# A change to a kernel

A Trainium2 kernel in Tile. Each change is traced through the code before it is run; then its result is given, and at the end why.

## The inputs

From the reference program:

~~~python
D_MODEL = 1024
BATCH = 1
SEQ = 512
DEPTH = 2
GRID_W = 64
CTX_LEN = 256
RMS_EPS = 1e-6
N_MOD = 6
SHORT_W = 3
HY_WIDTH = 512
HY_EMB = 33
HY_FF = 64
HY_FAST = 0.3
HY_SLOW = 1.5
HY_TARGET = 1e-2
HY_SHIFT = 0.05
ML_HEADS = 4
ML_HEAD_DIM = 128
ML_WIDTH = ML_HEADS * ML_HEAD_DIM
ML_CHUNK = 64
IN0_COLS = 3 * HY_WIDTH + 4 * ML_WIDTH + 4 * ML_HEADS
MLA_HEADS = 8
MLA_NOPE = 128
MLA_ROPE = 64
MLA_V = 128
MLA_Q_RANK = 384
MLA_KV_RANK = 256
MLA_SCALE = (MLA_NOPE + MLA_ROPE) ** -0.5
ROPE_AXIS = MLA_ROPE // 2
ROPE_BASE = 10000.0
Q_BLOCK = 128
D_FF = 2816
kernel_name = 'hybrid_hyena_mlstm_mla_prefix_dit'
F32 = jnp.float32
~~~

The reference program's inputs, by name, type and shape:

~~~text
x: float32 [1, 512, 1024]
c: float32 [1, 1024]
ctx: float32 [1, 256, 1024]
c_ctx: float32 [1024]
ada_w_0: float32 [1024, 6144]
ada_b_0: float32 [6144]
norm_mix_0: float32 [1024]
norm_ffn_0: float32 [1024]
w_in_0: float32 [1024, 3600]
hy_conv_w: float32 [3, 1536]
hy_conv_b: float32 [1536]
hy_fw1: float32 [33, 64]
hy_fb1: float32 [64]
hy_fw2: float32 [64, 64]
hy_fb2: float32 [64]
hy_fw3: float32 [64, 1024]
hy_freq: float32 [64]
hy_bias: float32 [512]
ml_conv_w: float32 [3, 1024]
ml_gate_b: float32 [16]
ml_norm_g: float32 [512]
w_out_0: float32 [1024, 1024]
ffn_up_0: float32 [1024, 5632]
ffn_conv_w_0: float32 [3, 2816]
ffn_conv_b_0: float32 [2816]
ffn_down_0: float32 [2816, 1024]
ada_w_1: float32 [1024, 6144]
ada_b_1: float32 [6144]
norm_mix_1: float32 [1024]
norm_ffn_1: float32 [1024]
mla_w_down: float32 [1024, 704]
mla_q_norm: float32 [384]
mla_kv_norm: float32 [256]
mla_w_uq: float32 [384, 1536]
mla_w_ukv: float32 [256, 2048]
mla_w_o: float32 [1024, 1024]
ffn_up_1: float32 [1024, 5632]
ffn_conv_w_1: float32 [3, 2816]
ffn_conv_b_1: float32 [2816]
ffn_down_1: float32 [2816, 1024]
final_norm: float32 [1024]
~~~

## The kernel

This version passes the check below. Parts that the changes do not touch are left out, as marked.

~~~python
import math
from contextlib import ExitStack
import concourse.bass as bass
import concourse.tile as tile
from concourse import mybir
from concourse._compat import with_exitstack
F32 = mybir.dt.float32
F32R = mybir.dt.float32r
I32 = mybir.dt.int32
AF = mybir.ActivationFunctionType
ALU = mybir.AluOpType
AX = mybir.AxisListType
PSUM = bass.MemoryType.PSUM
DRAM = bass.MemoryType.DRAM
P = 128
NL, NC, T = 512, 256, 768
D = 1024
KD = D // P
FF = 2816
NF = FF // P
EPS = 1e-6
Q_SCALE = 128 ** -0.5
MLA_SCALE = 192 ** -0.5
MAGIC = 12582912.0
NEG = -1.0e30
ALL = ((0, NL), (NL, NC))
LAT = ((0, NL),)
HALF = ((0, NC), (NC, NC))
CTX = ((NL, NC),)
THIRD = HALF + CTX
VEC = [
# ... lines 32 to 37 left out
VOFF, NV = {}, 0
# ... lines 39 to 41 left out
GROUPS = (8, 8, 6)
NCST = 3 * P + 20
@with_exitstack
def hybrid_kernel(ctx: ExitStack, tc: tile.TileContext, A, out, dbg=None):
    nc = tc.nc
    pe, act, dve, pool, sync = nc.tensor, nc.scalar, nc.vector, nc.gpsimd, nc.sync
    cp = ctx.enter_context(tc.tile_pool(name="cp", bufs=1))
    sp = ctx.enter_context(tc.tile_pool(name="sp", bufs=2))
    wp = ctx.enter_context(tc.tile_pool(name="wp", bufs=2))
    ap = ctx.enter_context(tc.tile_pool(name="ap", bufs=2))
    tp = ctx.enter_context(tc.tile_pool(name="tp", bufs=5))
    sl = ctx.enter_context(tc.tile_pool(name="sl", bufs=1))
    pg = ctx.enter_context(tc.tile_pool(name="pg", bufs=2, space=PSUM))
    pm = ctx.enter_context(tc.tile_pool(name="pm", bufs=3, space=PSUM))
    pa = ctx.enter_context(tc.tile_pool(name="pa", bufs=1, space=PSUM))
    dp = ctx.enter_context(tc.tile_pool(name="dp", bufs=1, space=DRAM))
    count = [0]
    def nm(s):
        count[0] += 1
        return f"{s}_{count[0]}"
    def temp(n=T, dt=F32):
        return tp.tile([P, n], dt, tag="t", name=nm("t"))
    def temp2(n=T, dt=F32):
        return tp.tile([P, n], dt, tag="u", name=nm("u"), bufs=4)
    def slot(i, shape, dt=F32):
        return sl.tile(shape, dt, tag=f"s{i}", name=nm("s"))
    def gtile():
        return pg.tile([P, 1024], F32, tag="g", name=nm("g"))
    def mtile():
        return pm.tile([P, 512], F32, tag="m", name=nm("m"))
    def atile():
        return pa.tile([P, 512], F32, tag="a", name=nm("a"))
    def f32(t):
        return t.bitcast(F32)
    def tt(o, a, b, op):
        return dve.tensor_tensor(o, a, b, op=op)
    def stt(o, a, s, b, op0, op1):
        return dve.scalar_tensor_tensor(o, a, s, b, op0=op0, op1=op1)
    def split(h, l, src, eng=dve):
        act.copy(h, src)
        eng.tensor_tensor(l, src, f32(h), op=ALU.subtract)
    def mm3(o, s, m, start, stop):
        pe.matmul(o, s[0], m[0], start=start, stop=False)
        pe.matmul(o, s[0], m[1], start=False, stop=False)
        pe.matmul(o, s[1], m[0], start=False, stop=stop)
    def load_w(src, n, raw=None, eng=dve, hold=None):
        if raw is None:
            raw = wp.tile([P, 1024], F32, tag="raw", name=nm("raw"))
            sync.dma_start(raw[:, :n], src)
        if hold:
            h, l = (slot(i, [P, 1024], F32R) for i in hold)
        else:
            h = wp.tile([P, 1024], F32R, tag="wh", name=nm("wh"))
            l = wp.tile([P, 1024], F32R, tag="wl", name=nm("wl"))
        split(h[:, :n], l[:, :n], raw[:, :n], eng)
        return h, l
    def load_wk(src, nk, eng=dve, hold=None):
        h, l = load_w(src.rearrange("p k m -> p (k m)"), nk * P, eng=eng, hold=hold)
        return tuple(t[:, : nk * P].rearrange("p (k m) -> p k m", m=P) for t in (h, l))
    def gemm(ps, w, mv, rng, k0=0, ks=None, first=True, last=True):
        ks = range(len(mv)) if ks is None else ks
        for k in ks:
            for i, (a, b) in enumerate(((0, 0), (0, 1), (1, 0))):
                for r, (lo, n) in enumerate(rng):
                    pe.matmul(
                        ps[r][:, :n] if type(ps) is list else ps[:, lo:lo + n], w[a][:, k - k0, :], mv[k][b][:, lo:lo + n],
                        start=first and k == ks[0] and i == 0,
                        stop=last and k == ks[-1] and i == 2,
                    )
    def gemm_pair(ps0, w0, ps1, w1, mv, rng):
        n = len(mv)
        for k in range(n):
            for ps, w in ((ps0, w0), (ps1, w1)):
                gemm(ps, w, mv, rng, ks=[k], first=k == 0, last=k == n - 1)
    if dbg:
        dbg(nc, 'constants')
    vecs = cp.tile([P, NV], F32, name="vecs")
    sync.dma_start(vecs, A["vecs"])
    cT = cp.tile([P, KD, 2], F32, name="cT")
    sync.dma_start(cT, A["cT"])
    def vec(name):
        o, c = VOFF[name]
        return vecs[:, o:o + c]
    hs_z = [ap.tile([P, 512], F32, tag="acc", name=nm("acc"))[:, :n] for _, n in ALL]
    hs_w3 = slot(21, [P, 1536])
    sync.dma_start(hs_w3[:33, 1024:1088], A["fw1"])
    for z, (lo, n) in zip(hs_z, ALL):
        sync.dma_start(z[:33, :], A["zT"][:, lo:lo + n])
    sync.dma_start(hs_w3[:64, 1088:1152], A["fw2"])
# ... lines 131 to 134 left out
    cst = cp.tile([P, NCST], F32, name="cst")
    sync.dma_start(cst, A["cst"][:, :NCST])
    ident, tri = cst[:, 0:P], (cst[:, P:2 * P], cst[:, 2 * P:3 * P])
    grp = cst[0:64, 3 * P + 2:3 * P + 18]
    identR = cp.tile([P, P], F32R, name="identR")
    dve.tensor_copy(identR, ident)
    ones = cp.tile([P, 2], F32, name="ones")
    dve.memset(ones, 1.0)
    x = []
    def load_x(slots):
        for i in range(len(slots)):
            s = slot(slots[i], [P, 2, T])
            k = len(x)
            sync.dma_start(s, A["xT"][:, k:k + 2, :])
            x.extend([s[:, 0, :], s[:, 1, :]])
    if dbg:
        dbg(nc, 'norms')
    def rsqrt(y, ms, t):
        dve.tensor_single_scalar(y.bitcast(I32), ms.bitcast(I32), 1, op=ALU.logical_shift_right)
        dve.tensor_scalar(y.bitcast(I32), y.bitcast(I32), -1.0, float(0x5F3759DF), op0=ALU.mult, op1=ALU.add)
        for _ in range(3):
            tt(t, y, y, ALU.mult)
            stt(t, t, -0.5, ms, ALU.mult, ALU.mult)
            stt(y, t, 1.5, y, ALU.add, ALU.mult)
    def part(acc, lo, n):
        if type(acc) is not list:
            return acc[:, lo:lo + n]
        c = int(lo >= NL)
        return acc[c][:, lo - NL * c:lo - NL * c + n]
    def norm_acc(acc, xa, first, eng=dve):
        if first:
            act.activation(acc, xa, AF.Square)
        else:
            sq = temp()[:, :xa.shape[1]]
            act.activation(sq, xa, AF.Square)
            eng.tensor_tensor(acc, acc, sq, op=ALU.add)
    def norm_scale(acc, n, dim, mid=None):
        nt = n // P
        ps = mtile()
        for i in range(nt):
            pe.matmul(ps[:, i:i + 1], acc[:, i * P:(i + 1) * P], ones[:, 0:1], start=True, stop=True)
        ms = sp.tile([P, 6], F32, tag="n1", name=nm("ms"))[:, :nt]
        y = sp.tile([P, 6], F32, tag="n2", name=nm("y"))[:, :nt]
        t = sp.tile([P, 6], F32, tag="n3", name=nm("nt"))[:, :nt]
        dve.tensor_scalar(ms, ps[:, :nt], 1.0 / dim, EPS, op0=ALU.mult, op1=ALU.add)
        rsqrt(y, ms, t)
        if mid:
            mid()
        g = [mtile() for _ in range((nt + 3) // 4)]
        for i in range(nt):
            o = g[i // 4][:, i % 4 * P:(i % 4 + 1) * P]
            pe.matmul(o, y[:, i:i + 1].to_broadcast([P, P]), ident, start=True, stop=True)
        return g
    def norm_apply(xa, g, a, b, dst, rng, eng=dve):
        n = sum(r[1] for r in rng)
        t = temp()
        for i, (lo, m) in enumerate(rng):
            tt(t[:, lo:lo + m], xa[:, lo:lo + m], g[i][:, :m], ALU.mult)
        f = temp()
        h, l = dst
        for i, (lo, m) in enumerate(rng):
            s = slice(lo, lo + m)
            if b is None:
                act.activation(h[:, s], t[:, s], AF.Copy, scale=a[i])
                stt(l[:, s], t[:, s], a[i], f32(h[:, s]), ALU.mult, ALU.subtract)
            else:
                act.activation(h[:, s], t[:, s], AF.Identity, scale=a[i], bias=b[i])
                pool.tensor_scalar(f[:, s], t[:, s], a[i], b[i], op0=ALU.mult, op1=ALU.add)
        if b is not None:
            eng.tensor_tensor(l[:, :n], f[:, :n], f32(h[:, :n]), op=ALU.subtract)
    if dbg:
        dbg(nc, 'modulation')
    sc = cp.tile([P, KD, 2], F32, name="sc")
    act.activation(sc, cT, AF.Silu)
    mods = [cp.tile([P, 48, 2], F32, name=f"mod{i}") for i in range(2)]
    def ada_store(layer, chunk, ps, nc_):
        bias = vec(f"ada_b_{layer}")[:, 4 * chunk:4 * chunk + 4].unsqueeze(2).to_broadcast([P, 4, nc_])
        o = mods[layer][:, 4 * chunk:4 * chunk + 4, 0:nc_]
        tt(o, ps[:, :4 * nc_].rearrange("p (m c) -> p m c", c=nc_), bias, ALU.add)
    def ada_raw():
        return ap.tile([P, 1024], F32, tag="ada", name=nm("ada"))
    scs = cp.tile([P, KD, 4], F32R, name="scs")
    split(scs[:, :, 0:2], scs[:, :, 2:4], sc)
    comb = cst[0:4, 3 * P:3 * P + 2]
    def ada_pe(layer, ch, fast):
        y = mtile()
        nr = 4 if fast else 2
        for u in range(4):
            n = (4 * ch + u) % 6
            raw = slot(8 + n, [P, 1024]) if n < 4 else ada_raw()
            sync.dma_start(raw, A[f"ada_{layer}"][ch, u])
            w = load_w(None, 1024, raw) if fast else [raw]
            for kk in range(2):
                k = 2 * u + kk
                for i in range(len(w)):
                    pe.matmul(y[0:nr, :], (scs if fast else sc)[:, k, :], w[i][:, kk * 512:(kk + 1) * 512],
                              start=k == 0 and i == 0, stop=k == 7 and i == len(w) - 1)
        ys = slot(4 + ch, [P, 512])
        act.copy(ys[0:nr, :], y[0:nr, :])
        ps = atile()
        for m in range(4):
            pe.matmul(ps[:, 2 * m:2 * m + 2], ys[0:nr, m * P:(m + 1) * P], comb[0:nr, :], start=True, stop=True)
        ada_store(layer, ch, ps, 2)
    fill = []
    def step():
        while fill:
            try:
                next(fill[0])
                return
            except StopIteration:
                fill.pop(0)
    def ada_dve(layer, chunks, nc_):
        for ch in chunks:
            accs = [ap.tile([P, 512], F32, tag="acc", name=nm("acc")) for _ in range(nc_)]
            for u in range(4):
                raw = ada_raw()
                sync.dma_start(raw, A[f"ada_{layer}"][ch, u])
                for kk in range(2):
                    k = 2 * u + kk
                    r = raw[:, kk * 512:(kk + 1) * 512]
                    for c in range(nc_):
                        if k == 0:
                            dve.tensor_scalar(accs[c], r, sc[:, k, c:c + 1], None, op0=ALU.mult)
                        else:
                            stt(accs[c], r, sc[:, k, c:c + 1], accs[c], ALU.mult, ALU.add)
                yield
            ps = atile()
            for m in range(4):
                for c in range(nc_):
                    pe.matmul(ps[:, nc_ * m + c:nc_ * m + c + 1], accs[c][:, m * P:(m + 1) * P], ones[:, 0:1],
                              start=True, stop=True)
            ada_store(layer, ch, ps, nc_)
    def mod_ab(layer, which, gain, n=2):
        m = mods[layer][:, :, 0:n]
        a = cp.tile([P, KD, 2], F32, name=nm("A"))
        o = 3 * which * KD
        stt(a[:, :, 0:n], m[:, o + KD:o + 2 * KD, :], 1.0, vec(gain).unsqueeze(2).to_broadcast([P, KD, n]),
            ALU.add, ALU.mult)
        return a, m[:, o:o + KD, :]
    def gate(layer, which, k, c):
        return mods[layer][:, (2 + 3 * which) * KD + k, c:c + 1]
    def cols(a, k):
        return [a[:, k, c:c + 1] for c in range(a.shape[2])]
    def norm_seg(xs, acc, a, b, dst, seg):
        lo, n = seg
        c = slice(int(lo >= NL), int(lo >= NL) + 1)
        s = slice(lo, lo + n)
        g = norm_scale(part(acc, lo, n), n, D)
        def apply():
            for k in range(KD):
                norm_apply(xs[k][:, s], g, [a[:, k, c]], [b[:, k, c]], [t[:, s] for t in dst[k]], ((0, n),), pool if k % 4 == 3 else dve)
        return apply
    def new_h(slots):
        hh = []
        for i in slots:
            s = slot(i, [P, 2, T], F32R)
            hh.append((s[:, 0, :], s[:, 1, :]))
        return hh
    if dbg:
        dbg(nc, 'hyena filters')
    kd = dp.tile([6, P, 1536], F32, name="kd")
    def sin_layer(w, kdim, b):
        g = gtile()
        for z, (lo, n) in zip(hs_z, ALL):
            pe.matmul(g[:64, lo:lo + n], w, z[:kdim, :], start=True, stop=True)
        a = temp2()[:64]
        k = temp2()[:64]
# ... lines 302 to 304 left out
        dve.tensor_scalar(k, k, -MAGIC, None, op0=ALU.add)
        stt(a, k, -6.28125, a, ALU.mult, ALU.add)
        stt(a, k, -1.9353071795e-3, a, ALU.mult, ALU.add)
        dve.tensor_scalar(a, a, 3.1415925, -3.1415925, op0=ALU.min, op1=ALU.max)
        for z, (lo, n) in zip(hs_z, ALL):
            act.activation(z[:64, :], a[:, lo:lo + n], AF.Sin)
    def filter_mlp():
        sin_layer(hs_w3[:33, 1024:1088], 33, "hy_fb1")
        sin_layer(hs_w3[:64, 1088:1152], 64, "hy_fb2")
    ks, kv = [], []
    def filters(lo, hi):
        for i in range(lo, hi):
            g = gtile()
            for c in range(2):
                pe.matmul(g[:, c * 512:(c + 1) * 512], hs_z[i // 4][:64, i % 4 * P:(i % 4 + 1) * P], hs_w3[:64, c * 512:(c + 1) * 512],
                          start=True, stop=True)
            e = temp2()[:, :512]
            act.activation(e, hs_b[:, 0:512], AF.Exp, scale=vec("tneg")[:, i:i + 1])
            hf, hb = temp2()[:, :512], e
            stt(hf, e, 0.05, g[:, 0:512], ALU.add, ALU.mult)
            stt(hb, e, 0.05, g[:, 512:1024], ALU.add, ALU.mult)
            if i % 3 == 0:
                kv[:] = [slot(12 + 4 * (i // 3) + n, [P, 3, 512], F32R) for n in range(4)]
            s, s2 = [kv[n][:, i % 3, :] for n in (0, 1)], [kv[n][:, i % 3, :] for n in (2, 3)]
            ke, ko = temp2()[:, :512], temp2()[:, :512]
            if i in (0, 4):
                pool.memset(hb[0:1, :], 0.0)
            tt(ke, hf, hb, ALU.add)
            tt(ko, hf, hb, ALU.subtract)
            if i in (0, 4):
                tt(ke[0:1, :], ke[0:1, :], hs_b[0:1, 512:1024], ALU.add)
            for (h_, l_), v_ in ((s, ke), (s2, ko)):
                act.copy(h_, v_)
                pool.tensor_tensor(l_, v_, f32(h_), op=ALU.subtract)
            ks.append((s, s2))
    def filter_spectra():
        for seg in range(2):
            nt = 4 - 2 * seg
            kt = ks[4 * seg:4 * seg + nt]
            for j in range(nt):
                w = load_wk(A["dft_f%d" % seg][j], 2 * nt)
                g = gtile()
                for part in range(2):
                    for t in range(nt):
                        wi = part * nt + t
                        mm3(g[:, part * 512:(part + 1) * 512], (w[0][:, wi, :], w[1][:, wi, :]), kt[t][part],
                            t == 0, t == nt - 1)
                kr, ki = temp2()[:, :512], temp2()[:, :512]
                act.copy(kr, g[:, 0:512])
                act.copy(ki, g[:, 512:1024])
                o = kd[4 * seg + j].rearrange("p (a b) -> p a b", b=512)
                sync.dma_start(o[:, 0, :], kr)
                if j == 0:
                    ny = mtile()
                    for t in range(nt):
                        mm3(ny[0:2, :], (w[0][:, nt + t, 0:2], w[1][:, nt + t, 0:2]), kt[t][0], t == 0, t == nt - 1)
                    kb = temp2()[:, :512]
                    pool.tensor_scalar(kb, kr, 1.0, None, op0=ALU.mult)
                    act.copy(kb[0:1, :], ny[0:1, :])
                    pool.memset(ki[0:1, :], 0.0)
                    kr = kb
                sync.dma_start(o[:, 1, :], ki)
                sync.dma_start(o[:, 2, :], kr)
    filter_mlp()
    acc = temp()
    for i in range(2):
        load_x([2 * i, 2 * i + 1])
        for k in range(4 * i, 4 * i + 4):
            norm_acc(acc, x[k], k == 0)
        ada_pe(0, i, i in (1,))
    ada_pe(0, 2, False)
    g_first = norm_scale(acc, T, D, lambda: ada_pe(0, 3, False))
    filters(0, 4)
    if dbg:
        dbg(nc, 'layer 0: norm, input projection')
    w_first = [load_wk(A["w_in"][j], KD) for j in (8, 4)]
    a, b = mod_ab(0, 0, "norm_mix_0")
    h = new_h(range(4, 12))
    for k in range(KD):
        norm_apply(x[k], g_first, cols(a, k), cols(b, k), h[k], ALL)
    def conv(ps, w, bias, dst, rng):
        for r, (lo, n) in enumerate(rng):
            d, s = dst[:, lo:lo + n], ps[r][:, :n] if type(ps) is list else ps[:, lo:lo + n]
            if bias is None:
                act.activation(d, s, AF.Copy, scale=w[:, 1:2])
            else:
                act.activation(d, s, AF.Identity, scale=w[:, 1:2], bias=bias)
            stt(d[:, 1:], s[:, :n - 1], w[:, 0:1], d[:, 1:], ALU.mult, ALU.add)
            stt(d[:, :n - 1], s[:, 1:], w[:, 2:3], d[:, :n - 1], ALU.mult, ALU.add)
    hcw = vec("hy_conv_w").rearrange("p (j w) -> p j w", w=3)
    hcb = vec("hy_conv_b")
    mcw = vec("ml_conv_w").rearrange("p (j w) -> p j w", w=3)
    x0d = dp.tile([4, P, T], F32, name="x0d")
    yhd = dp.tile([4, P, T], F32, name="yhd")
    sgd = dp.tile([4, P, T], F32, name="sgd")
    win = A["w_in"]
    gs = [slot(i, [P, 2, T]) for i in range(2)]
    fill.append(ada_dve(0, range(4, 10), 2))
    for j in range(4):
        wv, wx = w_first if j == 0 else [load_wk(win[n + j], KD) for n in (8, 4)]
        gv = gtile()
        gx = gtile() if j else [atile(), mtile()]
        if j == 0:
            gemm_pair(gv, wv, gx, wx, h, ALL)
        else:
            gemm(gv, wv, h, ALL)
            gemm(gx, wx, h, ALL)
        vt, xt = (ada_raw() for _ in range(2)) if j == 0 else (temp(), temp())
        vt, xt = vt[:, :T], xt[:, :T]
        conv(gv, hcw[:, 8 + j, :], hcb[:, 8 + j:9 + j], vt, ALL)
        conv(gx, hcw[:, 4 + j, :], hcb[:, 4 + j:5 + j], xt, ALL)
        pool.tensor_tensor(vt, vt, xt, op=ALU.mult)
        for lo, n in ALL:
            m, d = n // 2, gs[j // 2][:, j % 2, :]
            a_, b_ = vt[:, lo:lo + m], vt[:, lo + m:lo + n][:, ::-1]
            pool.tensor_tensor(d[:, lo:lo + m], a_, b_, op=ALU.add)
            pool.tensor_tensor(d[:, lo + m:lo + n], a_, b_, op=ALU.subtract)
        if j == 0:
            filters(4, 6)
# ... lines 424 to 427 left out
    for i in range(6):
        ps = mtile()
        for j in range(4):
            pe.transpose(ps[:, j * P:(j + 1) * P], gs[j // 2][:, j % 2, i * P:(i + 1) * P], ident)
        if i % 3 == 0:
            gh, gl = (slot(n + 10 * (i // 3), [P, 3, 512], F32R) for n in (2, 3))
        o = (gh[:, i % 3, :], gl[:, i % 3, :])
        split(o[0], o[1], ps)
        gT.append(o)
    for j in range(4):
        w = load_wk(win[j], KD)
        g = gtile()
        gemm(g, w, h, ALL)
        t = temp()
        conv(g, hcw[:, j, :], hcb[:, j:j + 1], t, ALL)
        sync.dma_start(x0d[j], t)
        for _ in range(1):
# ... lines 445 to 447 left out
    def load_d(src, n, dst):
        raw = wp.tile([P, 1024], F32, tag="raw", name=nm("raw"))
        sync.dma_start(raw[:, :n], src)
        w = dst[:, 0, :n], dst[:, 1, :n]
        split(*w, raw[:, :n])
        return w
    def load_iv(src):
        return load_d(src, 512, ap.tile([P, 2, 512], F32R, tag="ada", name=nm("ada")))
    def spectrum(seg, j):
# ... lines 457 to 475 left out
        tt(u1, pr, kk[:, 0, :], ALU.mult)
        tt(u3, pr, kk[:, 1, :], ALU.mult)
        tt(u2, pi, kk[:, 1, :], ALU.mult)
        tt(u4, pi, kk[:, 2, :], ALU.mult)
        pool.tensor_tensor(u1, u1, u2, op=ALU.subtract)
        split(yr[:, 0, :], yr[:, 1, :], u1, pool)
        pool.tensor_tensor(u3, u3, u4, op=ALU.add)
        split(yi[:, 0, :], yi[:, 1, :], u3, pool)
        return yr, yi
    def out_gate(hd):
        w = load_wk(win[20 + hd], KD)
        g = gtile()
        gemm(g, w, h, ALL)
        t = temp()
        act.activation(t, g[:, :T], AF.Sigmoid)
        act.activation(t, t, AF.Copy, scale=vec("ml_norm_g")[:, hd:hd + 1])
        sync.dma_start(sgd[hd], t)
    def inverse(j, c, ys, y, iv, w, first, last, half=None):
        for part in range(2):
            d = ys
            if half is not None:
                d = ys[:, (part ^ half) * w:(part ^ half) * w + w]
            mv = tuple(v[:, part * w:(part + 1) * w] for v in iv)
            o = slice(c * P, (c + 1) * P)
            mm3(d, (y[part][:, 0, o], y[part][:, 1, o]), mv, first and part == 0, last and part == 1)
    gw = cp.tile([P, 8, 64], F32, name="gw")
    bb = cp.tile([P, 2, 64], F32, name="bb")
    ga, cm, mprev, rl = (cp.tile([P, 64], F32, name=nm("gv")) for _ in range(4))
    grR = cp.tile([P, 16], F32R, name="grR")
    maskR = cp.tile([P, 2, P], F32R, name="maskR")
    ex = cp.tile([P, 4, 64], F32, name="ex")
    wst, wss, dec, emt = (ex[:, i, :] for i in range(4))
    rrs = slot(1, [P, 2, 512], F32R)
    scr = slot(20, [P, T + 6 * P])
    def gates():
        gg = gtile()
        wg = load_w(A["w_g"], KD * 16)
        gemm(gg[:16, :], [w[:, :KD * 16].rearrange("p (k m) -> p k m", m=16) for w in wg], h, ALL)
        gsb = scr[:, 0:T]
        act.copy(gsb[:16, :], gg[:16, :T])
        yield
        ps = gtile()
        gps = ps[:, :96].rearrange("p (i c) -> p i c", c=16)
        for i in range(6):
            pe.transpose(gps[:, i, :], gsb[:16, i * P:(i + 1) * P], ident[:16, :16])
        ig, fg, e1, e2, s2, lf, amax, rr = (gw[:, i, :] for i in range(8))
        gb = vec("ml_gate_b")
        for o, off in ((ig, 0), (fg, 4)):
            dve.memset(o, 20.0 if off else 0.0)
            v = o.rearrange("p (d s) -> p d s", d=2)[:, :, :24].rearrange("p d (j c) -> p d j c", c=4)
            def bc(b, n):
                return gb[:, b:b + 4].unsqueeze(1).to_broadcast([P, n, 4])
            tt(v[:, 0, 0:2, :], gps[:, 4:6, off:off + 4], bc(off, 2), ALU.add)
            tt(v[:, 0, 2:6, :], gps[:, 0:4, off:off + 4], bc(off, 4), ALU.add)
            tt(v[:, 1, :, :], gps[:, ::-1, 8 + off:12 + off], bc(8 + off, 6), ALU.add)
        dve.tensor_scalar(e1, fg, -1.0, None, op0=ALU.mult)
        tt(e1, e1, fg, ALU.min)
        act.activation(e1, e1, AF.Exp)
        dve.tensor_scalar(e2, e1, 2.0, None, op0=ALU.add)
        dve.reciprocal(e2, e2)
        tt(e1, e1, e2, ALU.mult)
        tt(s2, e1, e1, ALU.mult)
        dve.tensor_scalar(e2, s2, 1.0 / 15, None, op0=ALU.mult)
        for c in (13, 11, 9, 7, 5, 3):
            stt(e2, e2, 1.0 / c, s2, ALU.add, ALU.mult)
        stt(e2, e2, 1.0, e1, ALU.add, ALU.mult)
        dve.tensor_scalar(fg, fg, 0.0, None, op0=ALU.min)
        stt(lf, e2, -2.0, fg, ALU.mult, ALU.add)
        yield
        ps = gtile()
        for d in range(2):
            pe.matmul(ps[:, d * 32:d * 32 + 32], tri[d], lf[:, d * 32:d * 32 + 32], start=True, stop=True)
        pe.matmul(ps[:, 64:128], ones[:, 0:1].to_broadcast([P, P]), lf, start=True, stop=True)
        dve.tensor_copy(bb, ps[:, :128].rearrange("p (a b) -> p a b", b=64))
        tt(ga, ig, bb[:, 0, :], ALU.subtract)
        yield
        ps = gtile()
        pe.transpose(ps[:64, :P], ga, ident)
        aT, cT2 = scr[:64, T:T + P], scr[:64, T + P:T + 2 * P]
        dve.tensor_copy(aT, ps[:64, :P])
        dve.tensor_tensor_scan(cT2[0:32, :], aT[0:32, :], aT[0:32, :], -3.0e38, op0=ALU.max, op1=ALU.max)
        dve.tensor_tensor_scan(cT2[32:64, ::-1], aT[32:64, ::-1], aT[32:64, ::-1], -3.0e38, op0=ALU.max, op1=ALU.max)
        yield
        ps = gtile()
        pe.transpose(ps[:, :64], cT2, ident[:64, :64])
        dve.tensor_copy(cm, ps[:, :64])
        yield
        ps = gtile()
        pe.matmul(ps[:, 0:32], ident[:, P - 1:P].to_broadcast([P, P]), cm[:, 0:32], start=True, stop=True)
        pe.matmul(ps[:, 32:64], ident[:, 0:1].to_broadcast([P, P]), cm[:, 32:64], start=True, stop=True)
        dve.tensor_copy(amax, ps[:, :64])
        dve.memset(mprev, 0.0)
        dve.memset(rl, 0.0)
        def stp(t, j):
            return t.rearrange("p (d s) -> p d s", d=2)[:, :, 4 * j:4 * j + 4]
# ... lines 571 to 576 left out
        ps = gtile()
        pe.transpose(ps[:64, :P], rr, ident)
        hm = scr[:64, T + 2 * P:T + 6 * P]
        sync.dma_start(hm, A["headmask"])
        hm3 = hm.rearrange("p (h t) -> p h t", t=P)
        stt(hm3, hm3, -1.0, ps[:64, :P].unsqueeze(1).to_broadcast([64, 4, P]), ALU.mult, ALU.mult)
        split(rrs[:64, 0, :], rrs[:64, 1, :], hm)
        dve.tensor_copy(grR[:64, :], grp)
        mk = scr[:, 0:2 * P]
        sync.dma_start(mk, A["cst"][:, NCST:])
        dve.tensor_copy(maskR, mk.rearrange("p (d t) -> p d t", d=2))
        tt(ex[:, 0, :], mprev, rr, ALU.subtract)
        tt(ex[:, 1, :], ga, rl, ALU.subtract)
        tt(ex[:, 2, :], mprev, rl, ALU.subtract)
        stt(ex[:, 3, :], bb[:, 0, :], -1.0, rr, ALU.mult, ALU.subtract)
        act.activation(ex, ex, AF.Exp)
        yield
    gate_ = gates()
    yc = [spectrum(1, 0)]
    next(gate_)
    yc.append(spectrum(1, 1))
    out_gate(0)
    next(gate_)
# ... lines 600 to 602 left out
    for c in range(4):
        ys = g0[:, c * NC:(c + 1) * NC]
        for j in range(2):
            inverse(j, c, ys, yc[j], iv[j], NC, j == 0, j == 1)
        xt = temp()[:, :NC]
        sync.dma_start(xt, x0d[c][:, NL:])
        tt(xt, xt, ys, ALU.mult)
        sync.dma_start(yhd[c][:, NL:], xt)
    ysl = [mtile(), mtile(), mtile(), atile()]
    for j in range(4):
        if j < 3:
            yl.append(spectrum(0, j + 1))
            if j < 2:
                out_gate(j + 1)
# ... lines 617 to 621 left out
    for c in range(4):
        t, xt = temp2()[:, :NL], temp()[:, :NL]
        sync.dma_start(xt, x0d[c][:, :NL])
        act.copy(t, ysl[c])
        y = temp2()[:, :NL]
        pool.tensor_tensor(y[:, :NC], t[:, :NC], t[:, NC:], op=ALU.add)
        pool.tensor_tensor(y[:, NC:][:, ::-1], t[:, :NC], t[:, NC:], op=ALU.subtract)
        pool.tensor_tensor(y, y, xt, op=ALU.mult)
        sync.dma_start(yhd[c][:, :NL], y)
    if dbg:
# ... lines 632 to 634 left out
    for u in range(4):
        w = load_w(A["w_v"][u], 1024)
        order = [(kk, i) for kk in range(2) for i in range(6)] if u < 3 else [(kk, i) for i in range(6) for kk in range(2)]
        for kk, i in order:
# ... lines 639 to 644 left out
    for s in range(2):
        v = slot(20 + s, [P, 3, 4, P + 1])
        pool.memset(v[:, :, :, P:], 1.0)
        for i in range(3):
            src = vps[3 * s + i].rearrange("p (h d) -> p h d", d=P)
            if i % 2:
                dve.tensor_copy(v[:, i, :, :P], src)
            else:
                act.copy(v[:, i, :, :P], src)
            V1.append(v[:, i, :, :])
    S = [slot(i, [P, 3, 4, P]) for i in (14, 15)]
    kt = [slot(i, [P, 3, 4, P]) for i in (16, 17)]
    qsl = [slot(i, [P, 2, T]) for i in (2, 3)]
    qs = [qsl[hd // 2][:, hd % 2, :] for hd in range(4)]
    for hd in range(4):
        wq = load_wk(win[12 + hd], KD)
        g = gtile()
        gemm(g, wq, h, ALL)
        t = temp()
        conv(g, mcw[:, hd, :], None, t, ALL)
        act.activation(t, t, AF.Silu)
        act.activation(qs[hd], t, AF.Copy, scale=Q_SCALE)
        for _ in range(2):
            step()
        wk = load_wk(win[16 + hd], KD)
        g = gtile()
        gemm(g, wk, h, ALL)
        t = temp()
        conv(g, mcw[:, 4 + hd, :], None, t, ALL)
        act.activation(t, t, AF.Silu)
        if hd == 3:
# ... lines 676 to 695 left out
    def finish(i):
        hi = hsum[i]
        ss = sp.tile([P, 4], F32, tag="o1", name=nm("ss"))
        y = sp.tile([P, 4], F32, tag="o2", name=nm("oy"))
        t = sp.tile([P, 4], F32, tag="o3", name=nm("ot"))
# ... lines 701 to 706 left out
        def rest():
            ps = mtile()
            for hd in range(4):
                pe.transpose(ps[:, hd * P:(hd + 1) * P], tr[:, hd, :], ident)
            sg = temp()[:, :512].rearrange("p (h d) -> p h d", d=P)
            sync.dma_start(sg, sgd.rearrange("h p t -> p h t")[:, :, i * P:(i + 1) * P])
            tt(hi, sg, ps.rearrange("p (h d) -> p h d", d=P), ALU.mult)
            if i < 4:
                c = slice(i * P, (i + 1) * P)
                split(mixl[0][:, :, c], mixl[1][:, :, c], hi[:, 0:3, :], pool)
                split(mixl[2][:, 0, c], mixl[2][:, 1, c], hi[:, 3, :])
        return rest
    def col(n):
        j, d = divmod(n, 2)
        return j, d, order[d][j], d * 32 + 4 * j
    def weights(n):
# ... lines 723 to 727 left out
        W = Wn[:, n % 2]
# ... lines 729 to 737 left out
    def quad():
        return gtile().rearrange("p (a b) -> p a b", b=512)[:, :, :258].rearrange("p a (c v) -> p a c v", v=129)
    def output(n, pr):
# ... lines 741 to 756 left out
        den = sp.tile([P, 4], F32, tag="den", name=nm("den"))
# ... lines 758 to 780 left out
    def project(w, mv, layer, which, m, rng, acc=None, off=0):
        g = gtile()
        full = {HALF: LAT, THIRD: ALL}.get(rng, rng)
        gemm(g[:, off:], w, mv, tuple((lo - off, n) for lo, n in full))
        for lo, n in full:
            s = slice(lo, lo + n)
            stt(x[m][:, s], g[:, s], gate(layer, which, m, int(lo >= NL)), x[m][:, s], ALU.mult, ALU.add)
            if acc is not None:
                norm_acc(part(acc, lo, n), x[m][:, s], m == 0)
    def passes(src, nk, mv, layer, which, segs, acc, norm):
        for m in range(KD - 2):
            project(load_wk(src(m), nk), mv, layer, which, m, segs, acc)
        w = [load_wk(src(m), nk) for m in (KD - 2, KD - 1)]
        apply = None
        for seg in segs:
            for i in range(2):
                project(w[i], mv, layer, which, KD - 2 + i, (seg,), acc)
            nxt = norm(seg)
            if apply:
                apply()
            apply = nxt
        return apply
# ... lines 803 to 830 left out
    for c in range(4):
        if c % 2 == 0:
            s = ap.tile([P, 2, 2, NC], F32R, tag="ada", name=nm("ada"))
# ... lines 834 to 840 left out
    acc = [ap.tile([P, 512], F32, tag="acc", name=nm("acc")) for _ in ALL]
    a, b = mod_ab(0, 1, "norm_ffn_0")
    hslots = (0, 1, 20, 21, 2, 3, 4, 11)
    def out_ctx(ms):
        for m in ms:
            project(load_wk(A["w_out"][m], KD, dve), mvc, 0, 0, m, CTX, acc, NL)
# ... lines 847 to 909 left out
    def tail_0(src, ng, acts):
        a, b = mod_ab(1, 0, "norm_mix_1")
        bh, bl = (cp.tile([P, KD, 2], F32R, name=nm("b")) for _ in range(2))
# ... lines 913 to 927 left out
    xd = dp.tile([KD, P, NL], F32, name="xd")
# ... lines 929 to 939 left out
    for r, (lo, n) in enumerate(ALL):
        act.copy(gs[:, lo:lo + n], gn[r][:, :n])
    def down(j, lat):
        w = load_wk(wd[j], KD)
        g = gtile()
        r = ((0, 256), (256, 258)) if lat else ((0, NL), (NL, NC + 2))
        gemm([g[:, 0:512], g[:, 512:1024]], w, h1, r)
        wb = sp.tile([P, 2], F32, tag="wb", name=nm("wb"))
        if lat:
            dve.tensor_copy(wb[:, 0:1], g[:, 768:769])
            return g, wb, ((0, 0, 256), (256, 512, 256))
        dve.tensor_copy(wb, g[:, NL:NL + 2])
        return g, wb, ((0, 0, NL), (NL, NL + 2, NC))
    def finish_down(dst, g, wb, pieces):
        for lo, po, n in pieces:
            d = dst[:, lo:lo + n]
            tt(d, g[:, po:po + n], gs[:, lo:lo + n], ALU.mult)
            act.activation(d, d, AF.Identity, bias=wb[:, int(lo >= NL):int(lo >= NL) + 1])
    kvs = slot(10, [P, 2, T])
    kvr = [kvs[:, i, :] for i in range(2)]
    acck = temp()
    for i in range(2):
        finish_down(kvr[i], *down(3 + i, False))
        norm_acc(acck, kvr[i], i == 0)
    def queries():
        for i in range(3):
            finish_down(qar[i], *down(i, True))
            norm_acc(accq, qar[i], i == 0)
    gk = norm_scale(acck, T, 256, queries)
    kvn = new_h((2, 3))
    kg = vec("mla_kv_norm")
    for i in range(2):
        norm_apply(kvr[i], gk, [kg[:, i:i + 1]] * 2, None, kvn[i], ALL)
    krs = slot(19, [P, 2, T], F32R)
    kr = []
    gq = norm_scale(accq, NL, 384, lambda: kr.extend(down(5, False)))
    qn_s = [slot(i, [P, 3, NL], F32R) for i in (12, 13)]
    qn = [(qn_s[0][:, i, :], qn_s[1][:, i, :]) for i in range(3)]
    qg = vec("mla_q_norm")
    for i in range(3):
        norm_apply(qar[i], gq, [qg[:, i:i + 1]], None, qn[i], LAT)
    t, sh = temp(), temp()
    finish_down(t, *kr)
    dve.stream_shuffle(sh[:, :NL], t[:, :NL], swap)
    tt(sh[:, :NL], sh[:, :NL], rope[:, 1, :], ALU.mult)
    tt(t[:, :NL], t[:, :NL], rope[:, 0, :], ALU.mult)
    tt(t[:, :NL], t[:, :NL], sh[:, :NL], ALU.add)
    split(krs[:, 0, :], krs[:, 1, :], t)
    def values(qr_):
        VH, VL = (slot((7, 9)[qr_ % 2] + n, [P, 6, 256], F32R) for n in range(2))
        w = load_w(A["w_uv"][qr_], 512)
        for i in range(0, 6, 2):
            ps = mtile()
            for e in range(2):
                for k in range(2):
                    mm3(ps[:, e * 256:(e + 1) * 256], tuple(hh[:, (i + e) * P:(i + e + 1) * P] for hh in kvn[k]),
                        tuple(t[:, k * 256:(k + 1) * 256] for t in w), k == 0, k == 1)
            p2 = ps.rearrange("p (a b) -> p a b", b=256)
            split(VH[:, i:i + 2, :], VL[:, i:i + 2, :], p2)
        return VH, VL
    def rope_q(pair):
        wr = load_wk(A["w_uq_r"][pair], 3)
        ps = mtile()
        gemm(ps, wr, qn, LAT)
        qr, sh = temp()[:, :NL], temp()[:, :NL]
        act.copy(qr, ps)
        dve.stream_shuffle(sh, qr, swap)
        tt(sh, sh, rope[:, 1, :], ALU.mult)
# ... lines 1008 to 1010 left out
        for e in range(2):
            a_, b_ = slice(64 * e, 64 * e + 64), slice(64 - 64 * e, 128 - 64 * e)
            act.copy(rs[a_, e, :], qr[a_, :])
            tt(rs[b_, e, :], qr[a_, :], f32(rs[a_, e, :]), ALU.subtract)
        return rs
    def head_k(hd):
        wk = load_w(A["w_uk"][hd], 256)
        g = gtile()
        gemm(g, [t[:, :256].rearrange("p (k m) -> p k m", m=P) for t in wk], kvn, ALL)
        kn = slot((6, 11)[hd % 2], [P, 2, T], F32R)
        split(kn[:, 0, :], kn[:, 1, :], g[:, :T])
        return kn
    def head_q(hd):
        wq = load_wk(A["w_uq_n"][hd], 3)
        ps = mtile()
        gemm(ps, wq, qn, LAT)
        qq = slot(14 + hd % 2, [P, 2, NL], F32R)
        split(qq[:, 0, :], qq[:, 1, :], ps)
        return qq
    def scores(hd, qt, rs, kn, qq):
        c = slice(qt * P, (qt + 1) * P)
        e = hd % 2
        a_ = slice(64 * e, 64 * e + 64)
        g = gtile()
        steps = [(qq[:, 0, c], kn[:, 0, :]), (qq[:, 0, c], kn[:, 1, :]), (qq[:, 1, c], kn[:, 0, :]),
                 (rs[:, e, c], krs[:, 0, :]), (rs[a_, e, c], krs[a_, 1, :])]
        for n, (s_, m_) in enumerate(steps):
            for lo, w_ in ALL:
                pe.matmul(g[:, lo:lo + w_], s_, m_[:, lo:lo + w_], start=n == 0, stop=n == 4)
        mx = sp.tile([P, 1], F32, tag="mx", name=nm("mx"))
        sm = sp.tile([P, 1], F32, tag="sm", name=nm("sm"))
        dve.tensor_reduce(mx, g[:, :T], axis=AX.X, op=ALU.max)
        dve.tensor_scalar(mx, mx, -MLA_SCALE, None, op0=ALU.mult)
        pt = temp2()
        act.activation(pt, g[:, :T], AF.Exp, scale=MLA_SCALE, bias=mx, accum_out=sm)
        dve.reciprocal(sm, sm)
        dve.tensor_scalar(pt, pt, sm, None, op0=ALU.mult)
        return pt
    def flip(pt, pp, e):
        m0, m1 = mtile(), mtile()
        for i in range(6):
            dst = m0[:, i * P:(i + 1) * P] if i < 4 else m1[:, (i - 4) * P:(i - 3) * P]
            pe.transpose(dst, pt[:, i * P:(i + 1) * P], ident)
        c = slice(e * P, (e + 1) * P)
        for ps, lo, n in ((m0, 0, 4), (m1, 4, 2)):
            split(pp[0][:, lo:lo + n, c], pp[1][:, lo:lo + n, c], ps[:, :n * P].rearrange("p (i t) -> p i t", t=P))
    def mixed(po, hd, pr_, V, pp):
        vs = slice(hd % 2 * P, (hd % 2 + 1) * P)
        for i in range(6):
            mm3(po[:, pr_ * 256:(pr_ + 1) * 256], (V[0][:, i, vs], V[1][:, i, vs]), (pp[0][:, i, :], pp[1][:, i, :]),
                i == 0, i == 5)
# ... lines 1062 to 1066 left out
    for hd in range(4, 8):
        if hd < 6:
            o = ap.tile([P, 2, NL], F32R, tag="ada", name=nm("ada"))
        else:
            o = slot(hd - 4, [P, 2, NL], F32R)
        oh.append((o[:, 0, :], o[:, 1, :]))
    kq = [head_k(0)]
    V = [values(0)]
    rs = [rope_q(0)]
    kq = [(kq[0], head_q(0))]
    pts, pps, pos = {}, {}, {}
    for n in range(34):
        if n < 32:
            hd, qt = divmod(n, 4)
            pts[n] = scores(hd, qt, rs[hd // 2], *kq[hd])
            if qt == 1 and hd < 7:
                kq.append((head_k(hd + 1), head_q(hd + 1)))
            if qt == 3 and hd % 2 and hd < 7:
                rs.append(rope_q(hd // 2 + 1))
            if qt == 0 and hd % 2 and hd < 7:
                V.append(values((hd + 1) // 2))
        if 1 <= n < 33:
            i = (n - 1) // 2
            if n % 2:
                pps[i] = [slot(b_ + i % 2, [P, 6, 256], F32R) for b_ in (0, 20)]
            flip(pts.pop(n - 1), pps[i], (n - 1) % 2)
        if n >= 3 and n % 2:
            i = (n - 3) // 2
            hd, pr_ = divmod(i, 2)
            if pr_ == 0:
                pos[hd] = atile()
            mixed(pos[hd], hd, pr_, V[hd // 2], pps.pop(i))
            if pr_ == 1:
                split(oh[hd][0], oh[hd][1], pos.pop(hd))
    for i in range(3):
        n = min(3, KD - 3 * i)
        s = slot((12, 13, 14)[i], [P, 3, NL])
        sync.dma_start(s[:, :n, :], xd[3 * i:3 * i + n].rearrange("k p t -> p k t"))
        for k in range(n):
            x[3 * i + k] = s[:, k, :]
    acc = temp()[:, :NL]
    a, b = mod_ab(1, 1, "norm_ffn_1", 1)
    h = new_h((0, 1, 20, 21, 4, 6, 11, 15))
    apply = passes(lambda m: A["w_o"][m], KD, oh, 1, 0, HALF, acc, lambda seg: norm_seg(x, acc, a, b, h, seg))
    acc2 = temp()[:, :NL]
    fn = vec("final_norm")
    def final(seg):
        lo, n = seg
        g = norm_scale(acc2[:, lo:lo + n], n, D)[0]
        def apply():
            for k in range(KD):
                t = temp()[:, :n]
                stt(t, x[k][:, lo:lo + n], fn[:, k:k + 1], g[:, :n], ALU.mult, ALU.mult)
                sync.dma_start(out[k * P:(k + 1) * P, lo:lo + n], t)
        return apply
    def tail_1(src, ng, acts):
        return passes(src, ng, acts, 1, 1, HALF, acc2, final)
    apply = ffn(1, h, LAT, HALF, apply, tail_1, (7, 8, 9, 10, 18, 19, 16, 17, 5, 2), (18, 19))
    apply()
def constants():
    import numpy as np
    f = np.float32
    c = {}
    i = np.arange(P)
    ident = np.eye(P)
    trif = (i[:, None] <= i[None, :]).astype(f)
    trib = (i[:, None] >= i[None, :]).astype(f)
    small = np.zeros((P, 20))
    small[:4, 0:2] = [[1, 0], [0, 1], [1, 0], [0, 1]]
    small[:64, 2:18] = np.kron(np.eye(16), np.ones((4, 1)))
    c["cst"] = np.concatenate(
        [ident, trif, trib, small, np.where(trif > 0, 0, NEG), np.where(trib > 0, 0, NEG)], 1).astype(f)
    c["headmask"] = np.repeat(np.tile(np.eye(4), (16, 1)), P, axis=1).astype(f)
    zs, tn = [], []
    for L in (NL, NC):
        pos = np.arange(L, dtype=f)
        t = (pos / f(L - 1))[:, None]
        fr = np.linspace(1e-4, 15, 16, dtype=f)
        ang = f(2.0 * math.pi / L) * pos[:, None] * fr[None, :]
        zs.append(np.concatenate([t, np.cos(ang), -np.sin(ang)], -1).T)
        tn += [-t[j * P:(j + 1) * P, 0] for j in range(L // P)]
    c["zT"] = np.concatenate(zs, 1).astype(f)
    c["tneg"] = np.stack(tn, 1).astype(f)
    deltas = np.linspace(math.log(1e-2) / 0.3, math.log(1e-2) / 1.5, 512, dtype=f)
    c["absd"] = np.tile(np.abs(deltas)[None], (P, 1)).astype(f)
    for seg, L in enumerate((NL, NC)):
        n = 2 * L
# ... lines 1154 to 1157 left out
        C, S = np.cos(ang), np.sin(ang)
# ... lines 1159 to 1162 left out
        def tiles(ms, nr):
            return np.stack([
                np.stack([M[r * P:(r + 1) * P, j * P:(j + 1) * P] for M in ms for r in range(nr)], 1)
                for j in range(L // P)]).astype(f)
# ... lines 1167 to 1174 left out
    row, col = (tok // 64).astype(f), (tok % 64).astype(f)
# ... lines 1176 to 1181 left out
    c["rope"] = np.stack([np.tile(cos, (2, 1)), np.tile(sin, (2, 1))], 1).astype(f)
    return c
def layout(inp):
# ... lines 1185 to 1187 left out
    def units(w):
        K, M = w.shape
        return np.ascontiguousarray(w.reshape(K // P, P, M // P, P).transpose(2, 1, 0, 3))
    def rows(a):
        return np.ascontiguousarray(a.reshape(-1, P, a.shape[-1]).transpose(1, 0, 2))
    vecs = np.zeros((P, NV), np.float32)
    for name, (o, n) in VOFF.items():
        if name == "tneg":
            v = c["tneg"]
        elif name == "ml_gate_b":
            v = np.tile(inp[name][None], (P, 1))
# ... lines 1199 to 1210 left out
    a = {
# ... lines 1212 to 1219 left out
        "w_v": rows(w_in[:, 2560:3072]).reshape(P, 4, 1024).transpose(1, 0, 2),
        "w_g": rows(w_in[:, 3584:]).reshape(P, 128),
        "w_out": units(inp["w_out_0"]),
        "w_down": units(np.concatenate([wd, wd[:, 640:]], 1)),
# ... lines 1224 to 1234 left out
def build(shapes, dbg=None):
    import concourse.bacc as bacc
    nc = bacc.Bacc("TRN2", target_bir_lowering=False, num_devices=1)
    A = {n: nc.dram_tensor(f"in_{n}_dram", s, F32, kind="ExternalInput").ap() for n, s in shapes.items()}
    out = nc.dram_tensor("out_0_dram", (D, NL), F32, kind="ExternalOutput").ap()
    with tile.TileContext(nc) as tc:
        hybrid_kernel(tc, A, out, dbg)
    return nc
def kernel(**inputs):
    import numpy as np
    from concourse.bass_utils import run_bass_kernel_spmd
    a = layout(inputs)
    nc = build({n: v.shape for n, v in a.items()})
    r = run_bass_kernel_spmd(nc, [{f"in_{n}_dram": v for n, v in a.items()}], core_ids=[0])
    return np.ascontiguousarray(r.results[0]["out_0_dram"].T)[None]
~~~

## The check

Each version is built for the chip and then run in the instruction-level simulator with its race detector on. The run must end, and the outputs must be finite and agree with the reference within bounds. A version can fail by a data race, a semaphore race, a deadlock, NaN or inf, wrong values, a read of memory that it has not written, or a refusal by the build. The simulator fills memory that was never written with NaN and refuses most reads of bytes that still belong to an earlier tile. Tile gives a tile its slot at its first write; tiles of one tag take their slots in the order in which the code first writes them, while other ready work may be reordered; a deadlock over slots is found when the kernel is built. The race detector takes semaphore waits and drains, with what follows from them, as order. Queue order serves between TensorE's matmuls and transposes, except in the row-tile case below; on another engine it does not order a compute instruction's write after an earlier compute instruction's read, whatever the distance. It also counts as data races, when nothing orders them, two engines on one PSUM bank and 32-partition quadrant, reads included; two matmuls from different row tiles of one tiling mode into one bank and quadrant; and two Pool instructions in which different Q7 cores both read or both write the same 16 partitions, the cores being counted from each operand's start partition. A wait on an engine's compute instruction covers its earlier compute instructions. Most reads of SBUF or PSUM bytes last written under another tensor's name are refused, padding included.

## Change 1, to the kernel above

~~~diff
--- before.py
+++ after.py
@@ -220,8 +220,8 @@
         y = mtile()
         nr = 4 if fast else 2
         for u in range(4):
-            n = (4 * ch + u) % 6
-            raw = slot(8 + n, [P, 1024]) if n < 4 else ada_raw()
+            n = (4 * ch + u) % 10
+            raw = slot(4 + n, [P, 1024]) if n < 8 else ada_raw()
             sync.dma_start(raw, A[f"ada_{layer}"][ch, u])
             w = load_w(None, 1024, raw) if fast else [raw]
             for kk in range(2):
@@ -229,7 +229,7 @@
                 for i in range(len(w)):
                     pe.matmul(y[0:nr, :], (scs if fast else sc)[:, k, :], w[i][:, kk * 512:(kk + 1) * 512],
                               start=k == 0 and i == 0, stop=k == 7 and i == len(w) - 1)
-        ys = slot(4 + ch, [P, 512])
+        ys = temp()[:, :512]
         act.copy(ys[0:nr, :], y[0:nr, :])
         ps = atile()
         for m in range(4):
@@ -366,12 +366,13 @@
                 sync.dma_start(o[:, 1, :], ki)
                 sync.dma_start(o[:, 2, :], kr)
     filter_mlp()
+    ada_pe(0, 0, False)
     acc = temp()
     for i in range(2):
         load_x([2 * i, 2 * i + 1])
         for k in range(4 * i, 4 * i + 4):
             norm_acc(acc, x[k], k == 0)
-        ada_pe(0, i, i in (1,))
+    ada_pe(0, 1, True)
     ada_pe(0, 2, False)
     g_first = norm_scale(acc, T, D, lambda: ada_pe(0, 3, False))
     filters(0, 4)
@@ -509,15 +510,25 @@
     scr = slot(20, [P, T + 6 * P])
     def gates():
         gg = gtile()
-        wg = load_w(A["w_g"], KD * 16)
-        gemm(gg[:16, :], [w[:, :KD * 16].rearrange("p (k m) -> p k m", m=16) for w in wg], h, ALL)
+        raw = wp.tile([P, 1024], F32, tag="raw", name=nm("raw"))[:, :KD * 16]
+        sync.dma_start(raw, A["w_g"])
+        wg = slot(0, [P, KD, 48], F32R)
+        pool.memset(f32(wg), 0.0)
+        split(wg[:, :, 0:16], wg[:, :, 32:48], raw.rearrange("p (k m) -> p k m", m=16))
+        for k in range(KD):
+            for i in range(2):
+                for lo, n in ALL:
+                    pe.matmul(gg[:48, lo:lo + n], wg[:, k, :], h[k][i][:, lo:lo + n],
+                              start=k == 0 and i == 0, stop=k == KD - 1 and i == 1)
         gsb = scr[:, 0:T]
-        act.copy(gsb[:16, :], gg[:16, :T])
+        act.copy(gsb[:48, :], gg[:48, :T])
         yield
         ps = gtile()
         gps = ps[:, :96].rearrange("p (i c) -> p i c", c=16)
         for i in range(6):
-            pe.transpose(gps[:, i, :], gsb[:16, i * P:(i + 1) * P], ident[:16, :16])
+            for q in (0, 32):
+                c = slice(q, q + 16)
+                pe.matmul(gps[:, i, :], gsb[c, i * P:(i + 1) * P], ident[c, c], start=q == 0, stop=q > 0)
         ig, fg, e1, e2, s2, lf, amax, rr = (gw[:, i, :] for i in range(8))
         gb = vec("ml_gate_b")
         for o, off in ((ig, 0), (fg, 4)):
@@ -1098,10 +1109,12 @@
             mixed(pos[hd], hd, pr_, V[hd // 2], pps.pop(i))
             if pr_ == 1:
                 split(oh[hd][0], oh[hd][1], pos.pop(hd))
+    xs = []
     for i in range(3):
         n = min(3, KD - 3 * i)
         s = slot((12, 13, 14)[i], [P, 3, NL])
         sync.dma_start(s[:, :n, :], xd[3 * i:3 * i + n].rearrange("k p t -> p k t"))
+        xs.append(s)
         for k in range(n):
             x[3 * i + k] = s[:, k, :]
     acc = temp()[:, :NL]
@@ -1112,12 +1125,22 @@
     fn = vec("final_norm")
     def final(seg):
         lo, n = seg
-        g = norm_scale(acc2[:, lo:lo + n], n, D)[0]
+        s = slice(lo, lo + n)
+        pk = (2, 5) if lo else range(6)
+        for k in pk:
+            act.activation(x[k][:, s], x[k][:, s], AF.Copy, scale=fn[:, k:k + 1])
+        g = norm_scale(acc2[:, s], n, D)[0][:, :n]
         def apply():
-            for k in range(KD):
-                t = temp()[:, :n]
-                stt(t, x[k][:, lo:lo + n], fn[:, k:k + 1], g[:, :n], ALU.mult, ALU.mult)
-                sync.dma_start(out[k * P:(k + 1) * P, lo:lo + n], t)
+            gc = temp()[:, :n]
+            act.copy(gc, g)
+            for i, ks in ((0, (0, 1, 2)), (1, (3, 4, 5)), (2, (6, 7))):
+                for k in ks:
+                    if k in pk:
+                        pool.tensor_tensor(x[k][:, s], x[k][:, s], gc, op=ALU.mult)
+                    else:
+                        stt(x[k][:, s], x[k][:, s], fn[:, k:k + 1], g, ALU.mult, ALU.mult)
+                o = out[ks[0] * P:(ks[-1] + 1) * P, s].rearrange("(k p) t -> p k t", p=P)
+                sync.dma_start(o, xs[i][:, :len(ks), s])
         return apply
     def tail_1(src, ng, acts):
         return passes(src, ng, acts, 1, 1, HALF, acc2, final)
~~~

### Trace

**Step 1. Hunks.**
- H1: `ada_pe` raw tiles rotate over `% 10`, using slots s4..s11 and then tag "ada".
- H2: `ys` moves from `slot(4 + ch)` to tag "t" (bufs 5).
- H3: `ada_pe(0, 0)` moves before `acc = temp()`; `ada_pe(0, 1, True)` moves after the `load_x` loop.
- H4a: `gates` builds `wg` in slot s0, shape [P, 8, 48] F32R, zeroed by `pool.memset`; the high part goes to columns 0:16 and the low part to 32:48. Matmuls write `gg[:48]` (tag "g", PSUM), and `gsb[:48]` is copied out.
- H4b: each transpose becomes two accumulating matmuls, with operands at partitions 0:16 and 32:48 and output `gps[:, i, :]`.
- H5: the `xs` list keeps slots s12, s13, s14.
- H6: `final` scales `x[k]` in place on ScalarE, Pool and VectorE, adds `gc` (tag "t"), and stores three grouped DMAs.

**Step 2. H1 slots.** The value of n = (4ch+u) % 10 runs as follows.
- ch0: n = 0..3, slots s4..s7.
- ch1: n = 4..7, slots s8..s11.
- ch2: n = 8, 9, 0, 1, giving ada, ada, s4, s5.
- ch3: n = 2..5, slots s6..s9.

Does any of these meet a live tile? `load_x` uses s0..s3 and `hs_w3` uses s21. In the printed lines `new_h(range(4, 12))` is first written in `norm_apply`, after ch3 has been traced, so each raw tile is released by its own matmuls or split. A raw tile is 4096 B per partition, below the 6144 B that `new_h` already asks of those slots. Lines 131 to 134, which define `hs_b`, are left out, so its slot cannot be checked.

**Step 3. H2 and H3, tag "t".** The first writes come in this order: `ys` of ch0, `acc`, seven `sq` tiles, then `ys` of ch1, ch2 and ch3.
- `acc` stays live until the matmuls of `norm_scale`, which come before `mid()`. The other four slots rotate.
- Each `ys` is read only as `ys[0:nr, ...]`, the rows that `act.copy(ys[0:nr, :], y[0:nr, :])` wrote.
- Tag "m" during ch3 holds `ps` of `norm_scale` (released after `tensor_scalar(ms, ...)`), then `y`, then two `g` tiles, within 3 bufs.

No cycle forms here.

**Step 4. H4a, slot s0.** Is s0 free when `gates` first runs? `gs[0]` holds s0 and is last read, in the printed lines, by the six-trip transpose loop, which precedes `next(gate_)`. The middle of `spectrum` is left out, so its slots are not known. `wg` is dead after the first `yield`, and its size is 8 × 48 × 4 = 1536 B.

Every byte that the matmul reads is written under `wg`'s name: the memset covers columns 16:32, and `split` covers the rest. The memset goes through an F32 view of a tile that a float32r matmul then reads. The Trainium skill does not say whether the builder accepts that, so it stays a possible refusal with no printed line behind it.

**Step 5. H4a, accumulation.** For `lo, n` = (0, 512) and (512, 256), the outputs lie in bank 0 and bank 1 of `gg`. Each bank gets `start` once, at k=0, i=0, and `stop` at k=7, i=1. All operands start at partition 0 with K=128, so there is a single row tile.

Rows 0:16 hold wh·(hh+hl), rows 16:32 hold zeros, and rows 32:48 hold wl·(hh+hl). `act.copy(gsb[:48, :], gg[:48, :T])` reads only written rows and columns 0:768. The sum of the two row groups equals the old product plus the small low×low term.

**Step 6. H4b, by hand.** The line is `pe.matmul(gps[:, i, :], gsb[c, i * P:(i + 1) * P], ident[c, c], start=q == 0, stop=q > 0)`.

| trip | operand partitions | K | output columns of `ps` | byte range |
|---|---|---|---|---|
| i=0, q=0 | 0:16 | 16 | 0:16 | 0..63 |
| i=0, q=32 | 32:48 | 16 | 0:16 | 0..63 |
| i=3, q=0 and 32 | the same | 16 | 48:64 | 192..255 |
| i=5, q=0 and 32 | the same | 16 | 80:96 | 320..383 |

All twelve outputs lie in the first 2 KiB bank of `ps`, on all 128 partitions, so on all four quadrants. The arithmetic is sound: `ident[32:48, 32:48]` is a 16×16 identity. Each `start` clears the bank's bits only after the earlier group has finished accumulating.

**Step 7. Is the pair ordered?** The Trainium skill ("TensorE: Matmul & The Clock Gate") states that the row of the tile position follows the start partition of the operands. It also states that small-K matmuls sliced at 32i run concurrently in distinct row groups. So q=0 is row tile 0 and q=32 is row tile 32, both with K=16 and M=128, which is one tiling mode.

The Trainium skill ("PSUM — Partial Sum Buffer") warns that different row tiles cannot use one bank at the same time and that software has to synchronise them. It measured a collision error from 4 fp32 columns upward, and these matmuls write 16.

No line stands between the two matmuls. Tile gives two TensorE instructions queue order only, and the check excludes queue order across row tiles. The removed `pe.transpose` calls all read from partition 0, one row tile, so this hazard is new. The pair i=0, q=0 and i=0, q=32 is a PSUM bank conflict on every schedule, and the q=32 to next q=0 pair repeats it.

**Step 8. H5 and H6, values.** For lo=0, `pk` = 0..5: ScalarE multiplies by `fn`, Pool multiplies by `gc`, and k = 6, 7 take the `stt` with both factors. For lo=256, `pk` = (2, 5) and the rest take the `stt`.

Does the in-place scale corrupt the norm? `acc2[:, s]` is complete before `norm(seg)` is called, since `project` has already squared `x[6]` and `x[7]` for that segment. The later `project` for the second segment touches only columns 256:512. The store maps rows 0:384, 384:768 and 768:1024 to `xs[i][:, :len(ks), s]`. For i=2 it reads two of three planes, the two that were loaded.

**Step 9. H6, engines.** Pool reads `x[k]`, `gc` in SBUF, never PSUM. All its operands start at partition 0, so each Q7 core keeps its own 16 partitions. `act.copy(gc, g)` and the VectorE `stt` both read the bank of `g`, and Tile serialises same-bank pairs of two engines within one tensor. The `stt` has one PSUM input. `ffn` is left out, so its use of s12..s14 cannot be checked; `x` lived there already.

**Step 10. Weighing.** H1 to H3, H5 and H6 close on printed lines. A build refusal over the F32-view memset of `wg` would come earlier, but nothing printed establishes it. The row-tile conflict of step 7 is certain on every schedule once the run reaches the second `next(gate_)`. The forecast is a data race on the first bank of `ps` in `gates`.

Verdict before the run: it fails with a data race (chance of passing: 7 in 100).

### Result

The version failed with a data race.

~~~text
PsumBankConflict: PSUM bank conflict (core 0): PE WRITE(g_297_1836) and the earlier PE WRITE(g_297_1836) both use PSUM bank 0, partitions 0-31, and nothing orders them: the earlier instruction is PE instruction #931 and engine PE is only synchronized with PE instructions through #882. PSUM collision: two Tensor Engine matmuls from different row tiles (stationary operands at SBUF partitions 0 and 32, tiling mode 32x128) write the same PSUM bank quadrant (partitions 0-127 and 0-127) without ordering. The PE array runs different row tiles of one tiling mode concurrently; on trn2 this is NRT error 1004 (PSUM_COLLISION) at 4 or more fp32 columns per matmul and silently wrong sums at 1-2 columns.
Prior Instruction I-1837 :  PE Matmult wait:S[Activation_49]>=128 out=[dt.float32@g_297_1836_set:[[1024, 128], [1, 16]]] in=[dt.float32@cst_99_set:[[404, 16], [1, 16]], dt.float32@s_266_1674_set:[[1536, 16], [1, 128]]] start_tensor_calc=True stop_tensor_calc=False tile_size=(32, 128) tile_position=(0, 0) 
Current Instruction I-1838 :  PE Matmult out=[dt.float32@g_297_1836_set:[[1024, 128], [1, 16]]] in=[dt.float32@cst_99_set+12960:[[404, 16], [1, 16]], dt.float32@s_266_1674_set+49152:[[1536, 16], [1, 128]]] start_tensor_calc=False stop_tensor_calc=True tile_size=(32, 128) tile_position=(32, 0) 
~~~

## Trying a fix

Step 7 found this: I-1837 and I-1838 are its q=0 and q=32 matmuls into `g_297_1836`, bank 0, at tile positions (0, 0) and (32, 0); PE #931 is the earlier, and PE is synchronized only through #882. A repair must keep both on one row tile.

~~~diff
--- before.py
+++ after.py
@@ -529,5 +529,5 @@
             for q in (0, 32):
                 c = slice(q, q + 16)
-                pe.matmul(gps[:, i, :], gsb[c, i * P:(i + 1) * P], ident[c, c], start=q == 0, stop=q > 0)
+                pe.matmul(gps[:, i, :], gsb[:48, i * P:(i + 1) * P], ident[:48, c], start=q == 0, stop=q > 0)
         ig, fg, e1, e2, s2, lf, amax, rr = (gw[:, i, :] for i in range(8))
         gb = vec("ml_gate_b")
~~~

Both matmuls now read partitions 0:48 from row tile 0, so queue order serves. `ident[:48, c]` selects rows 0:16, then rows 32:48; every other product is a finite value times zero, since rows 16:32 of `gsb` hold zeros. The sum is unchanged and no space is added. The remaining risk lies in later parts that the race may have hidden, chiefly the grouped stores and in-place scaling of `final`; their traced values and order hold, so a pass is likely. Chance of passing: 88 in 100.

The patched version passed the check.

The run confirms the cure, on the simulator; the patched version was not run on a chip. All twelve matmuls keep their bank and start at partition 0, so queue order serves without a wait. Only the 16-row operand slices, and with them any overlap of the pair, are given up. "A repair must keep both on one row tile" is too strong: a wait between the two would also do, and so would separate banks, with the two parts then added by another engine. No other printed place needs mending. No hunk was tested alone.

## Why change 1 failed

The rule: two row tiles of one tiling mode may not write one PSUM bank and quadrant without a wait or an explicit drain between them, since TensorE queue order does not serve there. The message states it, and the Trainium skill ("PSUM — Partial Sum Buffer") agrees. Before the change, every `pe.transpose` of this loop read from partition 0, so one row tile wrote the bank.

A chip would be harmed: that page measured error 1004 from 4 fp32 columns upward.

The trace in hindsight. Step 7 decided it, and it holds. One sentence of step 6 and one of step 10 do not. The first, "Each `start` clears the bank's bits only after the earlier group has finished accumulating" takes for granted an order that the failing version lacked, between q=32 and the next q=0. The patched version supplies it. The second, "H1 to H3, H5 and H6 close on printed lines", claims too much: steps 2 and 9 had themselves left the slot of `hs_b` and the use of s12..s14 in `ffn` unchecked.

The doubt of steps 4 and 10 over `pool.memset(f32(wg), 0.0)` is settled for the build: it was accepted, and the patched version keeps the line. Steps 2, 4 and 9 left slot clashes open on left-out lines (`hs_b`, `spectrum`, `ffn`). The patched version keeps those hunks unchanged, and both versions built, which closes them. No second fault showed, and the trace named none.

To carry over. When a change makes matmuls with small K read their operands from different 32-partition starts, list the PSUM bank and quadrants each one writes. Two row tiles of one tiling mode in one bank and quadrant are not ordered by the TensorE queue, even inside one accumulation group.
